# A change to a kernel

A Trainium2 kernel in Tile. Each change is traced through the code before it is run; then its result is given, and at the end why.

## The inputs

From the reference program:

~~~python
D_MODEL = 1024
BATCH = 1
SEQ = 2048
DEPTH = 1
DEC_BATCH = 8
DEC_SEQ = 16
PAST_LEN = 512
CHUNK = 64
HEAD_DIM = 64
N_FOX = 6
N_RWKV = 6
N_MEM = 4
W_FOX = N_FOX * HEAD_DIM
W_RWKV = N_RWKV * HEAD_DIM
W_MEM = N_MEM * HEAD_DIM
D_MIX = W_FOX + W_RWKV + W_MEM
N_MEM_TOK = 256
LORA_W = 32
LORA_A = 32
Q_BLOCK = 128
NORM_EPS = 1e-6
GN_EPS = 64e-5
FOX_COLS = 4 * W_FOX + N_FOX
RWKV_COLS = 4 * W_RWKV + LORA_W + LORA_A
MEM_COLS = 2 * W_MEM
N_IN = FOX_COLS + RWKV_COLS + MEM_COLS
kernel_name = "fox_rwkv7_memxattn_streaming_step"
_drawn_inputs = setup_inputs
def setup_inputs(seed: int = 0) -> dict:
    key = jax.random.key(seed)
    ks = iter(jax.random.split(key, 48))
    def nrm(shape, s=1.0):
        return s * jax.random.normal(next(ks), shape, jnp.float32)
    def gain(shape):
        return 1.0 + 0.05 * nrm(shape)
    return {
        "x_prompt": nrm((BATCH, SEQ, D_MODEL)),
        "x_sample": nrm((DEC_BATCH, DEC_SEQ, D_MODEL)),
        "mem_prompt": nrm((BATCH, N_MEM_TOK, D_MODEL)),
        "cache_fox_k": nrm((DEPTH, DEC_BATCH, PAST_LEN, N_FOX, HEAD_DIM)),
        "cache_fox_v": nrm((DEPTH, DEC_BATCH, PAST_LEN, N_FOX, HEAD_DIM)),
        "cache_fox_logf": jax.nn.log_sigmoid(2.0 + nrm((DEPTH, DEC_BATCH, PAST_LEN, N_FOX))),
        "cache_mem_k": nrm((DEPTH, DEC_BATCH, N_MEM_TOK, N_MEM, HEAD_DIM)),
        "cache_mem_v": nrm((DEPTH, DEC_BATCH, N_MEM_TOK, N_MEM, HEAD_DIM)),
        "state_rwkv": nrm((DEPTH, DEC_BATCH, N_RWKV, HEAD_DIM, HEAD_DIM), 0.3),
        "state_rwkv_shift": nrm((DEPTH, DEC_BATCH, 1, RWKV_COLS)),
        "norm_g": gain((DEPTH, D_MODEL)),
        "w_in": nrm((DEPTH, D_MODEL, N_IN), D_MODEL ** -0.5),
        "fox_q_g": gain((DEPTH, HEAD_DIM)),
        "fox_k_g": gain((DEPTH, HEAD_DIM)),
        "fox_b_f": 2.0 + 0.1 * nrm((DEPTH, N_FOX)),
        "rwkv_mu": jax.random.uniform(next(ks), (DEPTH, RWKV_COLS), jnp.float32, 0.1, 0.9),
        "rwkv_w0": -0.5 + 0.5 * nrm((DEPTH, W_RWKV)),
        "rwkv_w_up": nrm((DEPTH, LORA_W, W_RWKV), 0.3 * LORA_W ** -0.5),
        "rwkv_a0": 0.1 * nrm((DEPTH, W_RWKV)),
        "rwkv_a_up": nrm((DEPTH, LORA_A, W_RWKV), 0.5 * LORA_A ** -0.5),
        "rwkv_k_k": 0.85 + 0.05 * nrm((DEPTH, W_RWKV)),
        "rwkv_k_a": gain((DEPTH, W_RWKV)),
        "rwkv_r_k": 0.1 * nrm((DEPTH, W_RWKV)),
        "rwkv_gn_w": gain((DEPTH, W_RWKV)),
        "rwkv_gn_b": 0.01 * nrm((DEPTH, W_RWKV)),
        "mem_norm_g": gain((DEPTH, D_MODEL)),
        "w_mem_kv": nrm((DEPTH, D_MODEL, 2 * W_MEM), D_MODEL ** -0.5),
        "mem_q_g": gain((DEPTH, HEAD_DIM)),
        "mem_k_g": gain((DEPTH, HEAD_DIM)),
        "w_out": nrm((DEPTH, D_MIX, D_MODEL), D_MIX ** -0.5),
    }
def setup_inputs(seed=0):
    import zlib
    import numpy as np
    out = dict(_drawn_inputs(seed))
    spreads = {}
    factors = {'cache_fox_logf': 3.513,
     'fox_q_g': 21.475,
     'rwkv_k_k': 89.248,
     'rwkv_gn_w': 4.286,
     'rwkv_gn_b': 34.599,
     'mem_q_g': 21.369}
    for name, (base, spread) in spreads.items():
        noise = np.random.default_rng([zlib.crc32(name.encode()), seed]).standard_normal(out[name].shape)
        drawn = base * np.exp(spread * noise) if base else spread * noise
        out[name] = __import__('jax').numpy.asarray(drawn.astype(out[name].dtype))
    for name, factor in factors.items():
        out[name] = (out[name] * factor).astype(out[name].dtype)
    return out
~~~

## The kernel

This version passes the check below. Parts that the changes do not touch are left out, as marked.

~~~python
import collections
import math
from contextlib import ExitStack
import concourse.bass as bass
import concourse.tile as tile
from concourse import mybir
from concourse._compat import with_exitstack
F32 = mybir.dt.float32
F32R = mybir.dt.float32r
BF16 = mybir.dt.bfloat16
AF = mybir.ActivationFunctionType
ALU = mybir.AluOpType
# ... lines 13 to 22 left out
PMB, PSB, PB, ZB, GRP, LAG, NKB, BIG, POB, PTB = 2, 2, 14, 2, 4, 1, 4, 8, 1, 3
# ... lines 24 to 45 left out
def kernel_body(ctx: ExitStack, tc: tile.TileContext, I: dict, O: dict):
    nc = tc.nc
    V, S, G, PE, SY = nc.vector, nc.scalar, nc.gpsimd, nc.tensor, nc.sync
    VG = G if VGP else V
    def mm(out, lhsT, rhs, start=True, stop=True):
        PE.matmul(out, lhsT, rhs, start=start, stop=stop, skip_group_check=True)
    def tt(e, out, a, b, op):
        e.tensor_tensor(out=out, in0=a, in1=b, op=op)
    def stt(out, a, s, b, op0, op1):
        V.scalar_tensor_tensor(out=out, in0=a, scalar=s, in1=b, op0=op0, op1=op1)
    def ts(e, out, a, s1, s2, op0, op1):
        e.tensor_scalar(out=out, in0=a, scalar1=s1, scalar2=s2, op0=op0, op1=op1)
    def bc(ap, shape):
        while len(ap.shape) < len(shape):
            ap = ap.unsqueeze(len(ap.shape))
        return ap.to_broadcast(shape)
    M, A_, SUB, MAX = ALU.mult, ALU.add, ALU.subtract, ALU.max
# ... lines 63 to 77 left out
    ident = ct("ident", [128, 128])
    SY.dma_start(ident, I["ident"])
# ... lines 80 to 100 left out
    with ExitStack() as p1:
        c1 = pools(p1, "c1")
        rv = pools(p1, "rv")
# ... lines 104 to 117 left out
        vh = c1t("vh", [128, 24])
        HW0, HA0, NKK, HKK, HKA, OHKA, GW5, GB5 = 0, 3, 6, 9, 12, 15, 18, 21
        for dst, src, s1, s2 in ((HW0, V_W0, 0.5, 0.0), (HA0, V_A0, 0.5, 0.0), (NKK, V_KK, -1.0, 0.0),
                                 (HKK, V_KK, 0.5, 0.0), (HKA, V_KA, 0.5, 0.0), (OHKA, V_KA, -0.5, 1.0),
                                 (GW5, V_GNW, 0.5, 0.0), (GB5, V_GNB, 0.5, 0.0)):
            ts(V, vh[:, dst:dst + 3], vec[:, src:src + 3], s1, s2, M, A_)
# ... lines 124 to 134 left out
        WX = [c1t(f"WX_{j}", [128, 8 * 65], F32, ce) for j in range(1)]
        XT = [c1t(f"XT_{j}", [128, 8, 64], F32, ce) for j in range(2)]
        for j in range(2):
            G.memset(XT[j], 0.0)
        AD = c1t("AD", [128, 8, 128])
        G.memset(AD, 0.0)
        inv_d = [dt(f"inv{j}_d", [16, 4160]) for j in range(2)]
        for x in inv_d:
            SY.dma_start(x.rearrange("a b -> (a b)").rearrange("(p c) -> p c", c=1024), AD[0:65].rearrange("p c t -> p (c t)"))
        first16 = c1t("first16", [128, 1])
        pj = pools(p1, "pj", bufs=3, space=bass.MemoryType.PSUM)
        pg = pools(p1, "pg", bufs=2, space=bass.MemoryType.PSUM)
# ... lines 147 to 189 left out
        def prep_x(tok0, n, xtok, xT, gcol, tiles=None, between=lambda: None):
# ... lines 191 to 197 left out
            for t0, t1 in ((0, 2), (2, 5)) if first else ((0, nt),):
                c0, c1 = 128 * t0, 128 * t1
                if first:
                    m = c1 - c0
                    sqs = [rv.tile([128, 8, 256], F32, tag="gm", name="xsq", bufs=2)] if not t0 else [
                        rv.tile([128, 5, 384], F32, tag="gm", name="xsq", bufs=2), rv.tile([128, 3, 384], F32, tag="su", name="xsq2")]
                    pq = ps.tile([128, 512], F32, tag="ra", name="pq")
                    if not t0:
                        threes = [ws.tile([128, 2, 4, 256], F32, tag="hl", name="xraw").rearrange("p x a b -> p (x a b)")[
                            :, 0:1920].rearrange("p (k c) -> p k c", k=3) for _ in range(2)]
                        threes += [rv.tile([128, 1, 640], F32, tag=t_, name="xraw") for t_ in ("bk", "bt")]
# ... lines 209 to 231 left out
                for t in range(t0, t1):
                    mm(pb[:, 128 * t - c0:128 * t - c0 + 128], rsq[:, t:t + 1].to_broadcast([128, 128]), ident)
# ... lines 234 to 236 left out
                for k in range(KC):
# ... lines 238 to 243 left out
                    for r_, o, a, b in cuts:
                        stt(raw[:, a:b], raw[:, a:b], vec[:, gcol + k:gcol + k + 1], r_[:, a - o:b - o], M, M)
# ... lines 246 to 250 left out
        def shifted(source, m, ci, blocks, it, key):
            xs = (rv if key in "gv" else rw).tile([128, 513], F32, tag="xsk" if key == "l" else "xs" + key, name="xs" + key,
# ... lines 253 to 256 left out
            for off, n in blocks:
# ... lines 258 to 260 left out
                stt(xs[:m, off:off + npr], out[:m, :npr], om, xs[:m, off:off + npr], M, A_)
                if it == 3:
                    S.copy(sho[:m, ci, 8:9], out[:m, npr - 1:npr])
                if off + n > 512:
                    sp = out[:m, npr:n].rearrange("p (s t) -> p s t", t=16)
                    S.copy(sho[:m, ci, 0:8], sp[:, :, 15])
                    xss = (rv if key in "gv" else rw).tile([128, 128], F32, tag="xssk" if key == "l" else "xss" + key, name="xss" + key, bufs=3)
                    x3 = xss[:m, :].rearrange("p (s t) -> p s t", t=16)
                    S.activation(x3[:, :, 1:16], sp[:, :, 0:15], AF.Identity, scale=mu)
                    G.tensor_copy(x3[:, :, 0], shp[:m, ci, :])
                    stt(x3, sp, om, x3, M, A_)
            if it < 3:
                G.tensor_copy(carry[:m, ci:ci + 1], xs[:m, 512:513])
            return xs[:m, 0:512], xss
        def lora_in(sb, blocks, it):
            def turned_(off, n):
                pt = pj.tile([128, 512], F32, tag="pj", name="plo")
                for t in range(n // 128):
                    PE.transpose(pt[0:64, 128 * t:128 * t + 128], sb[:, off // 128 + t, :], ident)
                return pt
            xs, xss = shifted(turned_, 64, 12, blocks, it, "l")
            for src, off, n in ((xs, 0, 512), (xss, 512, 128)):
                if src is None:
                    continue
                for j in range(2):
                    tmp = rw.tile([32, 512], F32, tag=("e1", "e3")[j], name="ltmp")[:, :n]
                    S.activation(tmp, src[32 * j:32 * j + 32, :n], AF.Identity if j else AF.Tanh)
                    hi = LW[0:32, j, off:off + n]
                    V.tensor_copy(hi, tmp)
                    V.tensor_copy(LW[64:96, j, off:off + n], hi.bitcast(F32))
                    tt(V, LW[32:64, j, off:off + n], tmp, hi.bitcast(F32), SUB)
        state = {"n": 0}
        quarters = [(0, 0), (1, 1), (0, 1), (1, 0)]
        def at(h, a=0):
            return slice(64 * (h ^ a), 64 * (h ^ a) + 64)
        def per_head(sq, nt):
            pss = ps.tile([128, 512], F32, tag="ra", name="pss")
            for t in range(nt):
                for j in range(2):
                    mm(pss[64 * j:64 * j + 64, t:t + nt + 1:nt], sq[:, 128 * t + 64 * j:128 * t + 64 * j + 64],
                       bones[:, 0:128:64].bitcast(F32))
            r = sm.tile([128, 8], F32, tag="inv", name="inv")[:, :2 * nt]
            V.tensor_copy(r, pss[:, :2 * nt])
            return r
        def spread(out, r, nt):
            n = 2 * nt
            pt = ps.tile([128, 512], F32, tag="ra", name="spt")
            PE.transpose(pt[0:n, 0:128], r, ident)
            rr = sm.tile([8, 128], F32, tag="spr", name="spr", bufs=1)[:n]
            S.copy(rr, pt[0:n, 0:128])
            sp_d = dt("sp_d", [8, 128], bufs=4)
            SY.dma_start(sp_d[:n], rr)
            for h in range(2):
                SY.dma_start(out[at(h)], sp_d[nt * h:nt * h + nt].rearrange("t p -> (t p)").partition_broadcast(64))
        def rwkv_in(p, k, r, v, g, sample, tok0):
            n, seg, nseg, nch = (128, 16, 8, 2) if sample else (512, 64, 8, 8)
            j = state["n"] % 2
            state["n"] += 1
            ar, xtb, nt = AR0[j], XT[j], n // 128
            lo_ = 512 if sample else 0
            seg3 = lambda ap: ap.rearrange("p (s t) -> p s t", t=seg)
            ch3 = lambda ap: ap.rearrange("p (c t) -> p c t", t=64)
            col = lambda base: vh[:, base + p:base + p + 1]
            t_ = {}
            for nm in ("e1", "e2", "e3", "e5"):
                t_[nm] = rw.tile([128, 512], F32, tag=nm, name=nm)[:, :n]
            e1, e2, e3, e5 = (t_[x] for x in ("e1", "e2", "e3", "e5"))
            iw = e2
            S.activation(ar[:, 1, :n], k, AF.Square, scale=vec[:, V_KK + p:V_KK + p + 1])
            inv = per_head(ar[:, 1, :n], nt)
            V.tensor_scalar_max(inv, inv, 1e-24)
            V.reciprocal(inv, inv)
            zw = ps.tile([128, 512], F32, tag="ra", name="zw")
            mm(zw[:, :n], WUP[:, 0, 128 * p:128 * (p + 1)], LW[:, 0, lo_:lo_ + n])
            S.activation(e1, zw[:, :n], AF.Tanh, bias=col(HW0), scale=0.5)
            za = ps.tile([128, 512], F32, tag="ra", name="za")
            mm(za[:, :n], WUP[:, 1, 128 * p:128 * (p + 1)], LW[:, 1, lo_:lo_ + n])
            S.activation(e3, za[:, :n], AF.Tanh, bias=col(HA0), scale=0.5)
            S.activation(e5, g, AF.Tanh, scale=0.5)
            gt = g
            stt(gt, e5, 1.0, g, A_, M)
            ts(V, e1, e1, 0.5, 0.5, M, A_)
            V.tensor_tensor_scan(e2, reset[:, 512:640] if sample else reset[:, 0:512], e1, 0.0, M, A_)
            wx = WX[0][:, :nseg * (seg + 1)].rearrange("p (s t) -> p s t", t=seg + 1)
            V.memset(wx[:, :, 0:1], 1.0)
            S.activation(wx[:, :, 1:seg + 1], seg3(e2), AF.Exp, scale=-C0)
# ... lines 347 to 371 stand in the diff
            pbn = ps.tile([128, 512], F32, tag="ra", name="pbn")
            eh = rw.tile([128, 512], F32R, tag="e2", name="eh")[:, :n]
            el = rw.tile([128, 512], F32R, tag="e3", name="el")[:, :n]
            S.copy(eh, e1)
            tt(G, el, e1, eh.bitcast(F32), SUB)
            mm(pbn[:, :n], bones, eh, stop=False)
            mm(pbn[:, :n], bones, el, start=False)
            bv = rv.tile([128, 512], F32, tag="bv", name="bv", bufs=2)[:, :n]
# ... lines 380 to 391 stand in the diff
            for t in range(1, 15):
                w = tmp[:nl, :t * (15 - t)].rearrange("p (a b) -> p a b", b=15 - t)
                tt(V, w, bc(yt[:, 0:t, t:t + 1], [nl, t, 15 - t]),
                   yt[:, t:t + 1, t + 1:].to_broadcast([nl, t, 15 - t]), M)
                tt(V, yt[:, 0:t, t + 1:], yt[:, 0:t, t + 1:], w, A_)
            V.memset(yt.rearrange("p a b -> p (a b)")[:, 0:256:17], 1.0)
            SY.dma_start(diagonal(inv_d[j]), yt)
            for h in range(2):
                for q in (0, 32):
                    SY.dma_start(xd[64 * h + q:64 * h + q + 32, :nch], rows_of(inv_d[j], h)[q:q + 32, :, q:q + 32])
            return p, sample, n, nch, tok0, ar, xtb, xd, gm, wc, gt, bv, bk, v
        def rwkv_mid(p, sample, n, nch, tok0, ar, xtb, xd, gm, wc, gt, bv, bk, v):
            ch3 = lambda ap: ap.rearrange("p (c t) -> p c t", t=64)
            if sample:
                for h in range(2):
                    V.memset(xtb[64 * h:64 * h + 32, :nch, 32:64], 0.0)
            else:
# ... lines 409 to 419 stand in the diff
                        qq = slice(32 * q, 32 * q + 32)
                        mm(gp[qq, 8 + c, :], g1[qq, c, :], xd[qq, c, :])
                stt(xd[:, :, 16:32], gp[:, 8:16, 16:32], first16, xd[:, :, 16:32], M, A_)
                V.transpose(xt_, xd)
# ... lines 424 to 430 stand in the diff
                    for a in (0, 64):
                        mm(gp[a:a + 32, 8 + c, :], g1[a + 32:a + 64, c, :], xd[a + 32:a + 64, c, :])
                for a in (0, 64):
                    S.copy(xtb[a:a + 32, :, 32:64], gp[a:a + 32, 8:16, :])
            for q in range(4):
                qq = slice(32 * q, 32 * q + 32)
                S.copy(xtb[qq, :nch, 32 * (q % 2):32 * (q % 2) + 32], xd[qq, :nch, :])
            if sample:
                for h in range(2):
                    V.tensor_copy(gm[at(h), h, :nch, 0:64], ch3(ar[at(h), 0, :n]))
            for a in range(2):
                if sample:
                    for c in range(nch):
                        z = bk[:, c, a, :].rearrange("p (s t) -> p s t", t=16)
                        tt(G, z, z, bc(wc[:, 4 * c:4 * c + 4], [128, 4, 16]), M)
                else:
                    tt(G, bk[:, :, a, :], bk[:, :, a, :], bc(wc, [128, 8, 64]), M)
            bt = rv.tile([128, 2, 8, 64], F32, tag="bt", name="bt")
            two = rv.tile([128, 2, 1024], F32, tag="su", name="su")
            if sample:
                sS, um_so = (two[:, j].rearrange("p (c h s v) -> p c h s v", c=2, h=2, s=4) for j in range(2))
                uv = rv.tile([128, 2, 2, 64], F32, tag="x1", name="sU")
                for h in range(2):
                    for c in range(2):
                        SY.dma_start(sS[64 * h:64 * h + 64, c, h, :, :],
                                     I["stateT"][4 * c:4 * c + 4, 2 * p + h].rearrange("s k v -> k s v"))
            else:
# ... lines 458 to 488 stand in the diff
        def rwkv_scan(p, sample, n, nch, tok0, ar, xtb, gm, bt, wc, gt, bv, su):
            ch3 = lambda ap: ap.rearrange("p (c t) -> p c t", t=64)
            if sample:
                sS, uv, um_so = su
                um, so = um_so[:, 0], um_so[:, 1]
                py = ps.tile([128, 8, 64], F32, tag="sc", bufs=2, name="sy")
                m4 = seqm.unsqueeze(2).to_broadcast([128, 4, 64])
                for c in range(nch):
                    sc = ps.tile([128, 8, 64], F32, tag="sc", bufs=2, name="sc")
                    pp_, pS = (sc[:, a:a + 4, :].rearrange("p a b -> p (a b)") for a in (0, 4))
                    for h in range(2):
                        mm(pp_[at(h)], gm[:, h, c, 0:64], sS[:, c, h])
                    pb = sm.tile([128, 64], F32, tag="pb", name="pb_")
                    w = sm.tile([128, 4, 64], F32, tag="w4", name="w4", bufs=1)
                    tt(V, w, pp_.rearrange("p (s v) -> p s v", v=64), m4, M)
                    V.tensor_reduce(out=pb, in_=w.rearrange("p s v -> p v s"), op=A_, axis=AX.X)
                    pu = sc[:, 0, :]
                    for h in range(2):
                        mm(pu[at(h)], xtb[at(h), c, :], pb[at(h)])
                    for h in range(2):
                        (V.tensor_copy if h else S.copy)(uv[at(h), h, c, :], pu[at(h)])
                    for h in range(2):
                        tt(V, um[:, h], uv[:, h, c, :].unsqueeze(1).to_broadcast([128, 4, 64]), m4, M)
                    for h in range(2):
                        mm(pS[at(h)], bt[:, h, c, :], um[:, h])
                    for h in range(2):
                        rr = at(h)
                        w = sm.tile([128, 4, 64], F32, tag="w4", name="w4b", bufs=1)
                        tt(V, w[rr], sS[rr, c, h, :, :], bc(wc[rr, 4 * c:4 * c + 4], [64, 4, 64]), M)
                        tt(V, so[rr, c], w[rr], pS[rr].rearrange("p (s v) -> p s v", v=64), A_)
                    for h in range(2):
                        mm(py[at(h), c, :], uv[:, h, c, :], gm[:, h, c, 64:128])
                    for h in range(2):
                        for s in range(4):
                            mm(py[at(h), c, 16 * s:16 * s + 16], sS[at(h), c, h, s, :],
                               ar[at(h), 1, 64 * c + 16 * s:64 * c + 16 * s + 16], start=False)
                return p, sample, n, nch, tok0, gt, bv, py, so
            uv, zr = su
            za = rv.tile([128, 8, 64], F32, tag="za", name="za")
            for c0 in range(0, 8, 4):
                pz = pg.tile([128, 4, 2, 64], F32, tag="gr", bufs=2, name="pz")
                for c in range(4):
                    for h in range(2):
# ... lines 532 to 549 stand in the diff
                    mm(pS[at(h), c, :], bt[:, h, c, :], uv[:, h, c, :], start=c == 0)
            py = ps.tile([128, 8, 64], F32, tag="sc", bufs=2, name="sy")
            for c in range(8):
                for h in range(2):
                    mm(py[at(h), c, :], uv[:, h, c, :], gm[:, h, c, 64:128], start=c == 0)
            st = rv.tile([128, 8, 64], F32, tag="st", name="st")
            cur, states = ST[:, p, :], []
            for c in range(8):
                states.append(cur)
                mm(pS[:, c, :], AD[:, c, :], cur, start=False)
                dst = st[:, c, :]
                stt(dst, cur, wc[:, c:c + 1], pS[:, c, :], M, A_)
                cur = dst
            for c in range(8):
                for h in range(2):
                    mm(py[at(h), c, :], states[c][at(h)], ya[at(h), c, :], start=False)
            G.tensor_copy(ST[:, p, :], cur)
            return p, sample, n, nch, tok0, gt, bv, py, None
        def rwkv_out(p, sample, n, nch, tok0, gt, bv, py, so):
            nt = n // 128
            two = rv.tile([128, 2, 512], F32, tag="bt", name="yd")
            ysb, sq = two[:, 0, :n], two[:, 1, :n]
            S.copy(ysb, py.rearrange("p c t -> p (c t)")[:, :n])
            yc = pg.tile([128, 512], F32, tag="gr", bufs=2, name="yc")[:, :n]
            mm(yc, centre, ysb)
            S.activation(sq, yc, AF.Square)
            S.copy(ysb, yc)
            r = per_head(sq, nt)
            rsqrt_small(r, r, 2 * nt, 1.0 / 64, GN_EPS)
            spread(sq, r, nt)
            stt(ysb, ysb, vh[:, GW5 + p:GW5 + p + 1], sq, M, M)
            stt(bv, bv, vh[:, GB5 + p:GB5 + p + 1], ysb, A_, A_)
            tt(V, bv, bv, gt, M)
            SY.dma_start(o_d[384 + 128 * p:384 + 128 * (p + 1), tok0:tok0 + n], bv)
            if sample:
                for c in range(2):
                    pt = pg.tile([128, 512], F32, tag="gr", bufs=2, name="pst")
                    for s in range(4):
                        PE.transpose(pt[0:64, 128 * s:128 * s + 128], so[:, c, s, :], ident)
                    sst = rv.tile([64, 4, 2, 64], F32, tag="gm", name="sst", bufs=2)
                    S.copy(sst, pt[0:64, :].rearrange("p (s h k) -> p s h k", h=2, k=64))
                    for h in range(2):
                        SY.dma_start(O["rs_s"][4 * c:4 * c + 4, 2 * p + h].rearrange("s v k -> v s k"), sst[:, :, h, :])
        GAIN = {"q": qg8[:, 0, :], "m": qg8[:, 1, :], "k": gains[:, 0, :], "K": gains[:, 1, :], "v": None, "V": None}
        def rows(ap, t0, nt):
            return ap[128 * t0:128 * (t0 + nt)].rearrange("(t p) c -> p t c", p=128)
        def targets(what, t, nt):
            if what in "KV":
                return [rows(x, t, nt) for x in ((mk_d, O["mk_p"]) if what == "K" else (mv_d, O["mv_p"]))]
            r = [rows({"q": q_d, "k": k_d, "v": v_d, "m": mq_d}[what], t, nt)]
            if what in "kv":
                r.append(rows(O[f"f{what}_s"], 0, 1) if t == 16 else rows(O[f"f{what}_p"], t, nt))
            return r
        def normed(o_, whats):
            nt, nh = o_.shape[1], o_.shape[2]
            sq = sm.tile([128, 8, 64], F32, tag="nsq", name="nsq", bufs=1)[:, :nt * nh]
            s4 = sq.rearrange("p (t h) d -> p t h d", h=nh)
            S.activation(s4, o_, AF.Square)
            r_ = sm.tile([128, 8], F32, tag="nr", name="nr")[:, :nt * nh]
            V.tensor_reduce(out=r_, in_=sq, op=A_, axis=AX.X)
            rsqrt_small(r_, r_, nt * nh, 1.0 / 64, EPS)
            tt(V, s4, o_, bc(r_.rearrange("p (t h) -> p t h", h=nh), [128, nt, nh, 64]), M)
            if len(set(whats)) == 1:
                whats = whats[:1]
            n = nh // len(whats)
            for j, w in enumerate(whats):
                tt(G, o_[:, :, n * j:n * j + n], s4[:, :, n * j:n * j + n],
                   GAIN[w].unsqueeze(1).unsqueeze(1).to_broadcast([128, nt, n, 64]), M)
        def put(out, parts, t0):
            nt, n = out.shape[1], len(parts)
            o_ = sm.tile([128, 512], F32, tag="qk", name="qk")[:, :128 * nt * n].rearrange("p (t c) -> p t c", t=nt)
            h4 = lambda ap: ap.rearrange("p t (h d) -> p t h d", d=64)
            whats = [w for w, _ in parts]
            S.copy(o_, out)
            n = sum(GAIN[w] is not None for w in whats)
            if n:
                normed(h4(o_[:, :, :128 * n]), whats[:n])
            spans_ = [(0, 2, parts[0])] if len(parts) == 2 and parts[1] == (whats[0], parts[0][1] + 128) else [
                (j, 1, x) for j, x in enumerate(parts)]
            for j, m, (w, c) in spans_:
# ... lines 630 to 649 left out
        def first_wide(hl, xk, nt, t0):
            sb = sm.tile([128, 512], F32, tag="gth", name="lsb")[:, :64 * nt].rearrange("p (t c) -> p t c", c=64)
            for a, m, out in token_major(hl, xk, nt, 198):
                t = 16 if a == 4 else t0 + a
                S.copy(sb[:, a:a + m], out[:, :, 128:192])
                tt(V, fl[:, t:t + m, :], out[:, :, 192:198], bf_b.unsqueeze(1).to_broadcast([128, m, 6]), A_)
                put(out[:, :, 0:128], [("m", 128)], t)
            return sb
        def gate(hl, c, dst, xk, blocks, tok0):
            for off, nb in blocks:
# ... lines 660 to 662 left out
                stt(th, th, 1.0, out[:, :nb], A_, M)
# ... lines 664 to 675 left out
        def constants():
# ... lines 677 to 682 left out
            stt(centre, bones.bitcast(F32), -1.0 / 64, ident, M, A_)
# ... lines 684 to 691 left out
        def forget():
# ... lines 693 to 705 left out
            for d_ in (15, 13, 11, 9, 7, 5, 3):
                stt(w[2], w[2], 1.0 / d_, w[1], A_, M)
            stt(w[2], w[2], 1.0, w[0], A_, M)
            V.tensor_scalar_min(lf, flf, 0.0)
            stt(lf, w[2], -2.0, lf, M, A_)
# ... lines 711 to 715 left out
            mm(pc[:, 96:192], one1.to_broadcast([128, 128]), lf[:, 0:96])
# ... lines 717 to 726 left out
            PE.transpose(pn[0:96, 0:128], nck.rearrange("p h t -> p (h t)"), ident)
# ... lines 728 to 735 left out
        def memory_x():
            tiles = [rw.tile([128, 2, 256], F32R, tag=t_, name="xm") for t_ in ("e1", "e2", "e3", "e5", "xsk", "xsr")]
            tiles.append(rv.tile([128, 2, 256], F32R, tag="xsg", name="xm", bufs=2))
            tiles.append(rv.tile([128, 2, 256], F32R, tag="bv", name="xm", bufs=2))
            memx.extend(prep_x(0, 256, I["mem"], I["memT"], V_MG, tiles))
        def last_columns():
            V.memset(sho[64:128, 12, :], 0.0)
            for c0 in range(0, 13, 4):
                cn = min(4, 13 - c0)
                pt = ps.tile([128, 512], F32, tag="ra", name="psh")
                for c in range(cn):
                    PE.transpose(pt[0:9, 128 * c:128 * c + 128], sho[:, c0 + c, :], ident)
# ... lines 748 to 760 left out
        for it in range(4):
# ... lines 762 to 780 left out
            for p in range(3):
                finish()
                cols = {}
                for two in ((("k", RW + 384, 3), ("r", RW, 0)), (("v", RW + 768, 6), ("g", RG, 9))):
                    hl = wd_load(*((c0 + 128 * p, 128) for _, c0, _ in two))
                    for j, (key, _, ci) in enumerate(two):
# ... lines 787 to 813 left out
        pt = ps.tile([128, 512], F32, tag="ra", name="pst")
        for p in range(3):
            PE.transpose(pt[0:64, 128 * p:128 * p + 128], ST[:, p, :], ident)
        sst = rv.tile([64, 6, 64], F32, tag="gm", name="sstp", bufs=2)
        S.copy(sst, pt[0:64, 0:384].rearrange("p (h k) -> p h k", k=64))
        SY.dma_start(O["rs_p"].rearrange("h v k -> v h k"), sst)
    with ExitStack() as p2:
# ... lines 821 to 840 left out
        S.copy(idr, ident)
        twos = c2t("twos", [128, 128])
        for j in range(4):
            jj = slice(32 * j, 32 * j + 32)
            ts(V, twos[jj].rearrange("p (a b) -> p a b", b=32), ident[jj, jj].unsqueeze(1).to_broadcast([32, 4, 32]), 2.0, None,
# ... lines 846 to 867 left out
        def turned_in(src, n):
            t_ = c2.tile([128, 4, 128], F32, tag="tok", name="tok", bufs=3)[:, :n // 128]
            SY.dma_start(t_, src.rearrange("(t p) c -> p t c", p=128))
            pt = qa.tile([128, 512], F32, tag="pt", bufs=PTB, name="pt")
            for t in range(n // 128):
                PE.transpose(pt[:, 128 * t:128 * t + 128], t_[:, t, :], ident)
# ... lines 874 to 877 left out
        def fox_keys(U, hp):
            cs = slice(128 * hp, 128 * hp + 128)
            U["K1"], U["K2"], U["vt"] = [], [], []
            def block(g0):
# ... lines 882 to 884 left out
                k1 = [at.tile([128, 512], F32R, tag="K1", name="K1", **more) for _ in range(2)]
                k2 = [at.tile([128, 512], F32R, tag="K2", name="K2", **more) for _ in range(2)]
# ... lines 887 to 908 left out
        def queries(U, q, qsrc, qb, hp, fox):
# ... lines 910 to 928 left out
            def fox_max(h, t, c0, nk):
                n = min(512, nk - c0)
                pm = (qb_.tile([128, 512], F32, tag="pm", name="pm", bufs=PMB) if hp or qb else
                      qa.tile([128, 512], F32, tag="pt", bufs=PTB, name="pm"))
                mm(pm[:, :n], q["Q1"][h][:, 128 * t:128 * t + 128], U["K1"][c0 // 512][h][:, :n])
                to = q["mx"][:, h, t, c0 // 512:c0 // 512 + 1]
                if c0 + n == nk:
                    V.tensor_tensor_reduce(out=pm[:, :n], in0=pm[:, :n], in1=mneg[:, 512 - n:], scale=1.0,
                                           scalar=-3.0e38, op0=A_, op1=MAX, accum_out=to)
                else:
                    V.tensor_reduce(out=to, in_=pm[:, :n], op=MAX, axis=AX.X)
            def mem_max(h, t):
                pm = qb_.tile([128, 512], F32, tag="pm", name="pm", bufs=PMB)
                for j in range(2):
                    mm(pm[:, 256 * j:256 * j + 256], q["Q1"][h][:, 128 * (t + j):128 * (t + j) + 128],
                       U["K1"][0][h])
                V.tensor_reduce(out=q["mx"][:, h, t:t + 2, 0], in_=pm.rearrange("p (t k) -> p t k", k=256), op=MAX,
# ... lines 946 to 958 left out
                pr = qa.tile([128, 512], F32, tag="pt", bufs=PTB, name="pr")
# ... lines 960 to 972 left out
        def attend(U, q, qb, hp, fox, gsrc, dst):
# ... lines 974 to 994 left out
            def values(kts):
# ... lines 996 to 1003 left out
                if kts[-1] == last - 1:
                    R["ob"] = lt.tile([128, 512], F32, tag="ob", name="ob")
                    S.copy(R["ob"], po)
                    if dst is None:
                        R["pd"] = qa.tile([128, 512], F32, tag="pt", bufs=PTB, name="pd")
                        for h in range(2):
                            mm(R["pd"][64 * h:64 * h + 64], one1.to_broadcast([128, 64]), R["z"][:, h])
# ... lines 1011 to 1018 left out
            def ending():
# ... lines 1020 to 1023 left out
                stt(R["ob"], rb, 0.5, R["ob"], M, M)
                U["ob"] = R["ob"]
            def sums():
# ... lines 1027 to 1031 left out
                pz = qa.tile([128, 512], F32, tag="pt", bufs=PTB, name="pz")
                mm(pz[:, 0:32], twos, zs)
                rc = wk.tile([32, 2, 32], F32, tag="rc", name="rc")
                V.reciprocal(rc[:, 0], pz[0:32, 0:32])
# ... lines 1036 to 1047 left out
        def sample(fox, hp):
# ... lines 1049 to 1053 left out
            def load():
# ... lines 1055 to 1067 left out
                pt = qa.tile([128, 512], F32, tag="pt", bufs=PTB, name="pt3")
                for j in range(1 + fox):
                    PE.transpose(pt[:, 128 * j:128 * j + 128], qt[:, j, :], ident)
# ... lines 1071 to 1088 left out
            def soft(h):
                hh, rr = 2 * hp + h, slice(64 * h, 64 * h + 64)
                pS = qb_.tile([128, 512], F32, tag="pm", name="pS3", bufs=PMB)
# ... lines 1092 to 1095 left out
                if fox:
                    V.tensor_tensor_reduce(out=sb[:, 0:512], in0=pS, in1=R["nbp"][:, h, :], scale=1.0, scalar=-3.0e38,
                                           op0=A_, op1=MAX, accum_out=st[:, 0:1])
                    pN = qb_.tile([128, 512], F32, tag="pm", name="pN3", bufs=PMB)
                    dg = R["D", h][:, 1920:2048]
                    ts(V, dg, ident, ncn_c[:, hh:hh + 1], None, M, ALU.bypass)
                    mm(pN[:, 0:128], R["qk"][rr, 0, :], R["qk"][rr, 1, :], stop=False)
                    mm(pN[:, 0:128], one1.to_broadcast([128, 128]), dg, start=False)
# ... lines 1104 to 1113 left out
            def turn(h):
                PT = R["PT", h] = (R["D", h][:, 1280:1920] if fox else R["D", h][:, 384:640]).rearrange("p (a b) -> p a b", b=128)
                for g0 in range(0, nall // 128, 4):
                    gn = min(4, nall // 128 - g0)
                    pt = qa.tile([128, 512], F32, tag="pt", bufs=PTB, name="pt3b")
                    for t in range(gn):
                        PE.transpose(pt[:, 128 * t:128 * t + 128], R["sb"][:, 128 * (g0 + t):128 * (g0 + t) + 128], ident)
                    S.copy(PT[:, g0:g0 + gn, :], pt[:, :128 * gn].rearrange("p (a b) -> p a b", b=128))
            def values():
                po = qa.tile([128, 512], F32, tag="pt", bufs=PTB, name="po3")
# ... lines 1124 to 1132 left out
                stt(R["gt"], po[:, 0:128], 0.5, R["gt"], M, M)
# ... lines 1134 to 1137 left out
            for h in range(2):
                r += [lambda f=f, h=h: f(h) for f in (masked, soft, turn)]
# ... lines 1140 to 1147 left out
        def out_weights(ks):
# ... lines 1149 to 1155 left out
            return W, [lambda k=k: load(k) for k in ks]
        def project(W, ks, t, xsrc, dst):
            n = len(ks)
            ts_ = slice(128 * t, 128 * t + 128)
            def load():
                ot = lt.tile([128, 3, 128], F32, tag="ot", name="ot", bufs=1)[:, :n]
                for a, k in enumerate(ks):
                    if a == 0 or k != ks[a - 1] + 1:
                        m = next((b for b in range(a + 1, n) if ks[b] != ks[b - 1] + 1), n) - a
# ... lines 1165 to 1170 left out
            def half(j):
                xt, oh = W["x", t], W["o", t]
                js = slice(512 * j, 512 * j + 512)
                py = qa.tile([128, 512], F32, tag="pt", bufs=PTB, name="py")
                for k in range(n):
                    for a, b in ((0, 0), (0, 1), (1, 0)):
                        mm(py, oh[:, a, k, :], W[ks[k]][:, b, js],
# ... lines 1178 to 1182 left out
        def project_last(W, held):
# ... lines 1184 to 1196 left out
            def split():
                ohs["held"] = hl = [lp.tile([128, 512], F32R, tag="P", name="hl", bufs=PB) for _ in range(2)]
                S.copy(hl[0], held["ob"])
                tt(V, hl[1], held["ob"], hl[0].bitcast(F32), SUB)
            def half(t, j, last):
                y, js = ys[t // 2][:, t % 2], slice(512 * j, 512 * j + 512)
                ks = (2,) if last else (1,)
                oh = [x[:, 128 * t:128 * t + 128] for x in ohs["held"]] if last else [ohs[t][:, a, 0, :] for a in range(2)]
                py = qa.tile([128, 512], F32, tag="pt", bufs=PTB, name="py")
                for k in ks:
                    for a, b in ((0, 0), (0, 1), (1, 0)):
                        mm(py, oh[a], W[k][:, b, js],
                           start=k == ks[0] and a + b == 0, stop=k == ks[-1] and a == 1)
# ... lines 1210 to 1223 left out
        for hp in range(2):
            samples += sample(False, hp)
        others = sum((sample(True, hp) for hp in range(3)), [])
# ... lines 1227 to 1248 left out
        at, mix = 0, []
# ... lines 1250 to 1254 left out
        for j, (_, main, nend) in enumerate(units):
# ... lines 1256 to 1276 left out
        for *_, f in mix:
            f()
    _arrange(nc, tc, pools)
_SEEN = {"PE": 55, "DVE": 35, "Activation": 35, "Pool": 80, "SP": 60}
# ... lines 1281 to 1295 left out
    def __call__(self, ctx, name, bufs=1, space=None):
# ... lines 1297 to 1302 left out
def _free(dims):
    n = 1
    for _, k in dims[1:]:
# ... lines 1306 to 1310 left out
        at = [off]
# ... lines 1312 to 1345 left out
class _Op:
    def __init__(self, i, eng):
# ... lines 1348 to 1353 left out
        if eng == "PE":
# ... lines 1355 to 1415 left out
def _program(nc):
# ... lines 1417 to 1419 left out
    history, deps, tiles, tile = {}, [], [], {}
    for k, i in enumerate(ins):
        use, dep = _touched(i), {}
# ... lines 1423 to 1438 left out
        tiles.append(sorted({n for _, n, t, _, _ in use if t is not None}))
    return ins, eng, cost, deps, tiles, tile
def _visits(prog):
    ins, eng, cost, deps, tiles, tile = prog
    node, nodes, run = [0] * len(ins), [], None
    for k, e in enumerate(eng):
        c = cost[k]
        if e == "PE" and c.plain and c.shape != (128, 128):
# ... lines 1447 to 1464 left out
        elif e == "PE":
            run = None
        node[k] = len(nodes)
        nodes.append(run if run is not None and run[0] == k and e == "PE" else [k])
# ... lines 1469 to 1482 left out
class _Array:
# ... lines 1484 to 1497 left out
    def run(self, c, ready):
        s, _ = self.starts(c, ready)
# ... lines 1500 to 1513 left out
class _Problem:
    def __init__(self, prog, runs, over):
        self.ins, self.eng, self.cost, deps, tiles, self.tile = prog
# ... lines 1517 to 1519 left out
        self.of = of = [self.eng[m[0]] for m in nodes]
        self.before = before = [sorted({node[j] for k in m for j in deps[k]} - {x}) for x, m in enumerate(nodes)]
        self.used = used = [sorted({n for k in m for n in tiles[k]}) for m in nodes]
        self.succ, self.soft, self.need = [[] for _ in nodes], [[] for _ in nodes], [len(d) for d in before]
# ... lines 1524 to 1537 left out
        self.after = [sorted({q for n in used[x] for q in over.get(pool[n], ())}) for x in range(count)]
        self.spent = [self.length([self.cost[k] for k in m], e) for m, e in zip(nodes, of)]
        self.below, gate = [0] * count, {}
        for x in range(count - 1, -1, -1):
            tail = 150 if of[x] == "PE" else 0
# ... lines 1543 to 1547 left out
    def seen(a, b):
        return (0 if a == "PE" else 15) if a == b != "SP" else _SEEN[b]
    @staticmethod
    def length(c, e):
        if e != "PE":
# ... lines 1553 to 1559 left out
    def emitted(self, weight):
        at, rank = 0, []
        for x in range(self.count):
            at += self.spent[x] if self.of[x] == "PE" else _STEP
# ... lines 1564 to 1568 left out
def _schedule(p, rank, stay, loose=()):
    nodes, cost, of, used, tile, pool, count = p.nodes, p.cost, p.of, p.used, p.tile, p.pool, p.count
# ... lines 1571 to 1573 left out
    free = dict.fromkeys(("PE", "DVE", "Activation", "Pool", "SP"), 0)
    array, held = _Array(), {"DVE": [], "Pool": []}
    ready, end, done, start = [0] * count, [0] * count, [False] * count, [0] * count
    released, alive, pooled, wire, base, order, why = {}, set(), {}, 0, 0, [], [[] for _ in nodes]
    cand = {e: [x for x in range(count) if not need[x] and of[x] == e] for e in free}
    def possible(x):
# ... lines 1580 to 1584 left out
        for n in used[x]:
            if n not in alive:
# ... lines 1587 to 1591 left out
                if n not in fresh:
                    if tag.rsplit("_", 2)[0] not in loose or len(free_at[tag]) <= j + 1:
# ... lines 1594 to 1596 left out
    while len(order) < count:
# ... lines 1598 to 1600 left out
        for e, xs in cand.items():
            b = None
            for x in xs:
# ... lines 1604 to 1606 left out
                if e == "PE":
# ... lines 1608 to 1619 left out
        _, _, x, e, s, r = best
# ... lines 1621 to 1639 left out
        elif e == "PE":
# ... lines 1641 to 1662 left out
        for z, t in [(z, s + 1) for z in p.soft[x]] + [(z, end[x] + p.seen(e, of[z])) for z in p.succ[x]]:
            ready[z] = max(ready[z], t if e != "PE" or of[z] != "PE" else s + 1)
# ... lines 1665 to 1669 left out
    for x in reversed(order):
        e = of[x]
        for j in p.before[x]:
            late[j] = min(late[j], late[x] - (1 if of[j] == e == "PE" else end[j] - start[j] + p.seen(of[j], e)))
        for j, at in why[x]:
            late[j] = min(late[j], late[x] - (at - start[j]))
    return total, start, late
def _arrange(nc, tc, pools):
    prog = _program(nc)
    runs = _visits(prog)
    p = _Problem(prog, runs, _overlaps(pools, prog[-1]))
    found = []
    for w, stay in _TRIES:
        rank = p.emitted(w)
        for _ in range(_AGAIN):
# ... lines 1685 to 1687 left out
    _, start = min(found, key=lambda x: x[0])
    at = {}
# ... lines 1690 to 1699 left out
    nc.cur_bb.bb.instructions = out + sorted(part, key=lambda x: at[x.name])
# ... lines 1701 to 1713 left out
def _layout(a):
# ... lines 1715 to 1749 left out
    out["ident"] = np.eye(128, dtype=f)
    it, tt = np.meshgrid(i % 64, i % 64, indexing="ij")
    causal = np.where(i[None, :] < 64, it < tt, it <= tt)
    same = it // 16 == tt // 16
# ... lines 1754 to 1778 left out
def kernel(**inputs):
# ... lines 1780 to 1783 left out
    return tuple(r.results[0][f"out_{n}"].reshape(s) for (n, _), s in zip(_OUTS, _SHAPES))
~~~

## The check

Each version is built for the chip and then run in the instruction-level simulator with its race detector on. The run must end, and the outputs must be finite and agree with the reference within bounds. A version can fail by a data race, a semaphore race, a deadlock, NaN or inf, wrong values, a read of memory that it has not written, or a refusal by the build. The simulator fills memory that was never written with NaN and refuses most reads of bytes that still belong to an earlier tile. Tile gives a tile its slot at its first write; tiles of one tag take their slots in the order in which the code first writes them, while other ready work may be reordered; a deadlock over slots is found when the kernel is built.

## Change 1, to the kernel above

~~~diff
--- before.py
+++ after.py
@@ -347,25 +347,41 @@
             S.activation(iw, e2, AF.Exp, scale=C0)
             wc = sm.tile([128, 8], F32, tag="wc", name="wc")
             V.tensor_copy(wc, wx[:, :, seg])
-            stt(seg3(ar[:, 0, :n]), seg3(k), col(NKK), wx[:, :, 0:seg], M, M)
+            gm = rv.tile([128, 2, 8, 128], F32, tag="gm", name="gm", bufs=2)
+            na = ar[:, 0, :n] if sample else gm[:, 0, 0:4, :].rearrange("p c t -> p (c t)")
+            stt(seg3(na), seg3(k), col(NKK), wx[:, :, 0:seg], M, M)
             spread(ar[:, 1, :n], inv, nt)
-            tt(V, ar[:, 0, :n], ar[:, 0, :n], ar[:, 1, :n], M)
+            if sample:
+                tt(V, na, na, ar[:, 1, :n], M)
+            else:
+                e4 = lambda ap, e: ap.rearrange("p (c e t) -> p c e t", e=2, t=64)[:, :, e, :]
+                for e in range(2):
+                    tt(V, e4(ar[:, 0, :], 1 - e), e4(na, e), e4(ar[:, 1, :], e), M)
             tt(V, seg3(ar[:, 1, :n]), seg3(r), wx[:, :, 1:seg + 1], M)
             ts(G, e5, e3, col(HKA), col(OHKA), M, A_)
             tt(G, e5, k, e5, M)
             stt(e3, e3, 1.0, iw, A_, M)
             bk = rv.tile([128, 8, 2, 64], F32, tag="bk", name="bk")
-            stt(bk[:, :nch, 0, :], ch3(k), vh[:, HKK + p:HKK + p + 1], ch3(e3), M, M)
-            tt(V, bk[:, :nch, 1, :], ch3(e5), ch3(iw), M)
+            if sample:
+                bs, ks, c4 = bk[:, :nch, 0, :], bk[:, :nch, 1, :], ch3
+            else:
+                b4 = bk.rearrange("p (c e) s t -> p c (e s) t", e=2)
+                bs, ks, c4 = b4[:, :, 1:3, :], b4[:, :, 0:4:3, :], lambda ap: ap.rearrange("p (c e t) -> p c e t", e=2, t=64)
+            stt(bs, c4(k), vh[:, HKK + p:HKK + p + 1], c4(e3), M, M)
+            tt(V, ks, c4(e5), c4(iw), M)
             tt(G, e1, r, e5, M)
             S.activation(e1, e1, AF.Identity, scale=vec[:, V_RK + p:V_RK + p + 1])
-            gm = rv.tile([128, 2, 8, 128], F32, tag="gm", name="gm", bufs=2)
+            blocks_ = ar.rearrange("p a (c t) -> p (a c) t", t=64)
             for c0 in range(0, nch, 4):
                 cn = min(4, nch - c0)
                 gp = [pg.tile([128, 4, 128], F32, tag="gr", bufs=2, name=f"gr{h}") for h in range(2)]
                 for c in range(c0, c0 + cn):
                     for h, a in quarters:
-                        mm(gp[h][at(h, a), c - c0, :], bk[at(h), c, a, :], ar[at(h), :, 64 * c:64 * c + 64])
+                        if sample:
+                            mm(gp[h][at(h, a), c - c0, :], bk[at(h), c, a, :], ar[at(h), :, 64 * c:64 * c + 64])
+                        else:
+                            o = c ^ 1
+                            mm(gp[h][at(a), c - c0, :], bk[at(h), c, a, :], blocks_[at(h), o:9 + c:8 + c - o, :])
                 for h in range(2):
                     tt(V, gm[:, h, c0:c0 + cn, :], gp[h][:, :cn, :],
                        maskG[:, 1 if sample else 0, :].unsqueeze(1).to_broadcast([128, cn, 128]), M)
@@ -380,12 +396,14 @@
             stt(bv, pbn[:, :n], 0.5, v, M, M)
             nl = 8 * nch
             xd = rv.tile([128, 8, 32], F32, tag="xd", name="xd", bufs=2)
-            rows_of = lambda t, h: t[nch * h:nch * h + nch, 0:4096].rearrange("c (r x) -> r c x", x=64)
+            rows_of = lambda t, h: (t[nch * h:nch * h + nch, 0:4096] if sample else t[1 - h:16:2, 0:4096]).rearrange(
+                "c (r x) -> r c x", x=64)
+            gmk = gm.rearrange("p h c x -> p (h c) x")
             diagonal = lambda t: t[:2 * nch].rearrange("a b -> (a b)").rearrange("(k z) -> k z", z=1040)[
                 :, 0:1024].rearrange("k (i x) -> k i x", x=64)[:, :, 0:16]
             ld = dt("ld", [16, 4160], bufs=2)
             for h in range(2):
-                SY.dma_start(rows_of(ld, h), gm[at(h), h, :nch, 0:64])
+                SY.dma_start(rows_of(ld, h), gm[at(h), h, :nch, 0:64] if sample else gmk[at(h), 1 - h::2, 0:64])
             yt = rw.tile([64, 16, 16], F32, tag="yt", name="yt")[:nl]
             SY.dma_start(yt, diagonal(ld))
             tmp = rw.tile([64, 56], F32, tag="ytmp", name="ytmp")
@@ -409,11 +427,12 @@
                 xt_ = rv.tile([128, 8, 32], F32, tag="x1", name="x1")
                 g1 = rv.tile([128, 8, 32], F32, tag="g1", name="g1")
                 V.transpose(xt_, xd)
+                gmk = gm.rearrange("p h c x -> p (h c) x")
                 gp = pg.tile([128, 16, 32], F32, tag="gr", bufs=2, name="gw")
                 for c in range(nch):
                     for q in range(4):
                         qq = slice(32 * q, 32 * q + 32)
-                        mm(gp[qq, c, :], gm[qq, q // 2, c, 32 * (q % 2):32 * (q % 2) + 32], xt_[qq, c, :])
+                        mm(gp[qq, c, :], gmk[qq, 2 * c + 1 - q // 2, 32 * (q % 2):32 * (q % 2) + 32], xt_[qq, c, :])
                 S.copy(g1, gp[:, 0:8, :])
                 for c in range(nch):
                     for q in range(4):
@@ -424,7 +443,7 @@
                 gp = pg.tile([128, 16, 32], F32, tag="gr", bufs=2, name="gx")
                 for c in range(nch):
                     for a in (0, 64):
-                        mm(gp[a + 32:a + 64, c, :], gm[a:a + 32, a // 64, c, 32:64], xt_[a:a + 32, c, :])
+                        mm(gp[a + 32:a + 64, c, :], gmk[a:a + 32, 2 * c + 1 - a // 64, 32:64], xt_[a:a + 32, c, :])
                 for a in (0, 64):
                     S.copy(g1[a + 32:a + 64], gp[a + 32:a + 64, 0:8, :])
                 for c in range(nch):
@@ -458,31 +477,42 @@
                 uv = two[:, 0].rearrange("p (h c v) -> p h c v", h=2, v=64)
                 zr = two[:, 1].rearrange("p (c a v) -> p c a v", a=2, v=64)
             turn = lambda to, src, h: mm(to, src, ident[at(h), at(h)])
-            pv = pg.tile([128, 8, 64], F32, tag="gr", bufs=2, name="pvt")
-            if not sample:
-                pa = pg.tile([128, 8, 64], F32, tag="gr", bufs=2, name="pat")
-            for c in range(nch):
-                for h in range(2):
-                    turn(pv[at(h, 1), c, :], v[at(h), 64 * c:64 * c + 64], h)
-                    if not sample:
-                        turn(pa[at(h), c, :], ar[at(h), 0, 64 * c:64 * c + 64], h)
-            for h in range(2):
-                S.copy(uv[at(h, 1), h], pv[at(h, 1), :nch])
-                if sample:
-                    S.copy(sS[at(h, 1), :, h], uv[at(h, 1), h].unsqueeze(2).to_broadcast([64, 2, 4, 64]))
-            if not sample:
-                S.copy(zr[:, :, 0, :], pa)
-                pm = pg.tile([128, 8, 64], F32, tag="gr", bufs=2, name="pmv")
+            if sample:
+                pv = pg.tile([128, 8, 64], F32, tag="gr", bufs=2, name="pvt")
                 for c in range(nch):
                     for h in range(2):
-                        mm(pm[at(h), c, :], gm[at(h, 1), h, c, 0:64], uv[at(h, 1), h, c, :])
+                        turn(pv[at(h, 1), c, :], v[at(h), 64 * c:64 * c + 64], h)
+                for h in range(2):
+                    S.copy(uv[at(h, 1), h], pv[at(h, 1), :nch])
+                    S.copy(sS[at(h, 1), :, h], uv[at(h, 1), h].unsqueeze(2).to_broadcast([64, 2, 4, 64]))
+                pt = [pg.tile([128, 8, 64], F32, tag="gr", bufs=2, name="pbt") for _ in range(2)]
+                for c in range(nch):
+                    for h, a in quarters:
+                        turn(pt[h][at(h, a), c, :], bk[at(h), c, a, :], h)
+                for h in range(2):
+                    S.copy(bt[:, h, :nch], pt[h][:, :nch])
+            else:
+                byh = lambda ap: ap.rearrange("p c (h v) -> p h c v", h=2)
+                pv = pg.tile([128, 4, 128], F32, tag="gr", bufs=2, name="pvt")
+                for c in range(4):
+                    PE.transpose(pv[:, c, :], v[:, 128 * c:128 * c + 128], ident)
+                for e in range(2):
+                    S.copy(uv[at(e), :, e::2, :], byh(pv)[at(e)])
+                pa = pg.tile([128, 4, 128], F32, tag="gr", bufs=2, name="pat")
+                for c in range(4):
+                    PE.transpose(pa[:, c, :], ar[:, 0, 128 * c:128 * c + 128], ident)
+                S.copy(zr[:, :, 0, :].rearrange("p (h c) v -> p h c v", h=2), byh(pa))
+                pm = pg.tile([128, 8, 64], F32, tag="gr", bufs=2, name="pmv")
+                for c in range(4):
+                    for h in range(2):
+                        for e in range(2):
+                            mm(pm[at(1 - e), 4 * h + c, :], gm[at(e), h, 2 * c + e, 0:64], uv[at(e), h, 2 * c + e, :])
                 V.tensor_copy(zr[:, :, 1, :], pm)
-            pt = [pg.tile([128, 8, 64], F32, tag="gr", bufs=2, name="pbt") for _ in range(2)]
-            for c in range(nch):
-                for h, a in quarters:
-                    turn(pt[h][at(h, a), c, :], bk[at(h), c, a, :], h)
-            for h in range(2):
-                S.copy(bt[:, h, :nch], pt[h][:, :nch])
+                for c0 in range(0, 8, 4):
+                    pt = pg.tile([128, 4, 128], F32, tag="gr", bufs=2, name="pbt")
+                    for c in range(4):
+                        PE.transpose(pt[:, c, :], bk[:, c0 + c].rearrange("p s t -> p (s t)"), ident)
+                    S.copy(bt[:, :, c0:c0 + 4, :], byh(pt))
             if sample:
                 return p, sample, n, nch, tok0, ar, xtb, gm, bt, wc, gt, bv, (sS, uv, um_so)
             return p, sample, n, nch, tok0, ar, xtb, gm, bt, wc, gt, bv, (uv, zr)
@@ -532,18 +562,20 @@
                         mm(pz[at(h), c], xtb[at(h), c0 + c, :], zr[at(h), c0 + c])
                 S.copy(za[:, c0:c0 + 4], pz[:, :, 0, :])
                 for h in range(2):
-                    (V.tensor_copy if h else S.copy)(uv[at(h), h, c0:c0 + 4], pz[at(h), :, 1, :])
+                    (V.tensor_copy if h else S.copy)(uv[at(h), c0 // 4, 1 - h::2, :], pz[at(h), :, 1, :])
             ya = rv.tile([128, 8, 64], F32, tag="ya", name="ya")
+            pz = [pg.tile([128, 2, 4, 64], F32, tag="gr", bufs=2, name="pa") for _ in range(2)]
             for a in range(2):
-                pz = pg.tile([128, 8, 64], F32, tag="gr", bufs=2, name="pa")
                 for c in range(8):
+                    u = at(1 - c % 2)
                     for h in range(2):
-                        mm(pz[at(h), c, :], za[at(h), c, :], gm[at(h), h, c, 64:128] if a else bt[at(h), h, c, :])
-                if a:
-                    tt(V, ya, pz, ch3(ar[:, 1, :n]), A_)
-                else:
-                    for h in range(2):
-                        S.copy(AD[at(h), :, at(h)], pz[at(h)])
+                        mm(pz[c % 2][at(h), a, c // 2, :], za[u, 4 * h + c // 2, :],
+                           gm[u, h, c, 64:128] if a else bt[u, h, c, :])
+            for e in range(2):
+                for h in range(2):
+                    S.copy(AD[at(h), e::2, at(h)], pz[e][at(h), 0])
+            for e in range(2):
+                tt(V, ya[:, e::2, :], pz[e][:, 1], ch3(ar[:, 1, :n])[:, e::2, :], A_)
             pS = ps.tile([128, 8, 64], F32, tag="sc", bufs=2, name="sc")
             for c in range(8):
                 for h in range(2):
~~~

### Trace

1. The hunks.
- Hunk 1: `gm` is declared earlier; its `[:, 0, 0:4, :]` becomes scratch `na`; `ar[:, 0]` is written with chunk pairs swapped; `bk` gets views `bs`, `ks`; the prompt Gram matmul gets `at(a)` and a strided `blocks_` operand.
- Hunk 2: `rows_of` uses rows `1-h:16:2`; the `ld` store reads `gmk[at(h), 1-h::2]`.
- Hunks 3 and 4: `gmk` index `2*c+1-q//2` and `2*c+1-a//64` in the `gw` and `gx` matmuls.
- Hunk 5: the sample branch keeps its code; the prompt branch uses full transposes into `pv`, `pa`, `pt` (tag `gr`, 2 slots) and a new `pm` layout.
- Hunk 6: new `uv` destination; two `pz` tiles by chunk parity; new writes of `AD` and `ya`.

2. Scratch `na`. `gm[:, 0, 0:4, :]` is 4×128 = 512 contiguous floats, all written by `stt(seg3(na), ...)` before `e4(na, e)` reads them. The later `tt(V, gm[:, h, c0:c0 + cn, :], ...)` overwrites them, and it depends on matmuls that read `ar[:, 0]`, the product of `na`. Chunk 2c+e lands at position 2c+1-e, that is chunk^1; both e together fill 512 columns. Input `ar[:, 1]` and output `ar[:, 0]` are disjoint. `gm` takes its slot earlier, and its tag is shared with `xsq` and `sst`; the call order in lines 762 to 813 is left out.

3. The `bk` views. `b4` has shape [128, 4, 4, 64], third index 2e+s. `bs = b4[:, :, 1:3]` is (even, s=1) and (odd, s=0). `ks = 0:4:3` is (even, s=0) and (odd, s=1). Even chunks hold k in slot 0 and b in slot 1; odd chunks the reverse. All four entries are written.

4. Operand shapes of the `bk` writes. Is `stt(bs, c4(k), ..., c4(e3), M, M)` legal with four dimensions? `bs` has steps 256, 64, 1 with counts 4, 2, 64; the inner two merge into 128 contiguous elements, so every operand has an equivalent form with two free dimensions. `ks` has steps 256, 192, 1 and does not merge; it goes to `tensor_tensor`. The Trainium skill, "DVE: scalar operands, raw-bit mode, write accounting and state across instructions", names a layout with three 3-D patterns, which covers three free dimensions. For `scalar_tensor_tensor` with three free dimensions as written the Trainium skill does not say; this stays a residual risk, not a finding.

5. Gram matmuls. `blocks_` has 16 blocks if `ar` is [128, 2, 512]; its declaration is left out. c=0: o=1, slice 1:9:7 gives 1 and 8. c=1: o=0, slice 0:10:9 gives 0 and 9. c=6: 7:15:7 gives 7 and 14. c=7: 6:16:9 gives 6 and 15. Each pair is (na of chunk c, r of chunk c). The output rows are `at(a)`, so `gm[:, h, c]` has b rows at `at(1 - c%2)` and k rows at `at(c%2)`. `gp[h]` is written only from row tile `at(h)`, one bank per row tile. The mask comes from `i % 64`, the same in both halves by the printed lines.

6. Inverse layout. `gmk` index is 8h'+c. `gmk[at(h), 1-h::2]` entry i is index 2i+1-h: head i//4, chunk 2(i%4)+1-h. For h=0 these are odd chunks, whose b rows are at `at(0)`; for h=1 even chunks, b rows at `at(1)`. Row 2i+1-h of `ld` receives it; the two h cover rows 0 to 15. `diagonal` walks all 16 rows, and `xd[at(h), i]` is read back through the same `rows_of`. So `xd` and `xtb` at (half h, entry i) belong to index 2i+1-h.

7. Hunks 3 and 4. q=0,1 give index 2c+1 on partitions 0 to 63; q=2,3 give 2c on 64 to 127; c=7 gives 15 and 14, in range. This equals the map of step 6, also for a=0 and a=64. Row and column tiles are unchanged.

8. Scaling of `bk` by `bc(wc, [128, 8, 64])` is per chunk for both slots, so the slot swap does not matter.

9. `pv`. Transposing 128 columns puts token t of chunk 2c+e on partition 64e+t, heads along columns. `uv[at(e), :, e::2, :]` receives v of chunk 2c+e at `at(e)`, the k-row half of step 5. Each `gr` tile here is 4×128×4 = 2048 bytes, one bank. The Trainium skill, "PSUM — Partial Sum Buffer", states that packed transposes are fine since nothing accumulates.

10. `pa`. Column block c holds position 2c (chunk 2c+1) then position 2c+1 (chunk 2c). So half h' of `zr[:, 4h+c, 0]` is head h, chunk 2c+1-h'. By step 6, entry i=4h+c at half h' is head h, chunk 2c+1-h'. They agree.

11. `pm`. Chunk 2c+e has k rows and v at `at(e)`; the result goes to `at(1-e)`, entry 4h+c, which by step 6 is chunk 2c+1-(1-e) = 2c+e. Do two row tiles collide in one bank? The same PSUM page warns of row tiles writing one bank × quadrant. Row tile e writes only partitions `at(1-e)`, so the quadrants differ. All 8 entries in both halves are written once before `V.tensor_copy(zr[:, :, 1, :], pm)`.

12. `bt`. Transposing `bk[:, c]` puts slot s on `at(s)`: b on `at(1 - c%2)`, k on `at(c%2)`, as in `gm`. Both c0 groups fill `bt`. Each `gr` tile is evacuated right after its writes, so two slots suffice.

13. Scan, first loop. `pz[at(h), c]` is entry c0+c: head c0//4, chunk 2c+1-h. `uv[at(h), c0//4, 1-h::2]` puts u at half h for chunks of parity 1-h, the b half. Step 9 wrote half h for parity h. `uv` is now complete, without overlap.

14. Second loop. `za[u, 4h + c//2]` with u = 1-c%2 is chunk 2(c//2)+c%2 = c, head h, and `gm[u, h, c]`, `bt[u, h, c]` are b rows. `pz[0]` is written only from row tile `at(1)`, `pz[1]` only from `at(0)`. Each tile is 2×4×64×4 = 2048 bytes. Every matmul starts and stops alone, so cleared bits lose no sum. Both tiles are live together and take both `gr` slots; their readers need only `AD`, `ya` and `ar`, and `gp` already forms such a pair. `AD[at(h), e::2, at(h)]` and `ya[:, e::2]` cover all eight chunks. The two trailing lines at 545 and 546 are the old `AD` copy replaced in the diff.

15. `pS` and `py` contract `bt`, `uv`, `gm` over all 128 partitions, with b against u and k against v in each parity. The sample path keeps the old layouts of `ar`, `bk`, `gm`.

16. Weighing. Every index map agrees, and every new read has a writer. Residual risks are the four-dimensional `stt(bs, ...)` at build and the earlier `gm` slot. The riskiest new access is `pm`, written from two row tiles in one bank, closed by its destination `pm[at(1 - e), ...]`. The version should pass.

Verdict before the run: it passes the check (chance of passing: 66 in 100).

### Result

The version passed the check. It also gave the right result on a Trainium2 chip.

## Why change 1 passed

A near version failed with a data race:

~~~text
PsumBankConflict: PSUM bank conflict (core 0): PE WRITE(pa_1706) and the earlier PE WRITE(pa_1706) both use PSUM bank 4, partitions 0-31, and nothing orders them: the earlier instruction is PE instruction #960 and engine PE is only synchronized with PE instructions through #948. PSUM collision: two Tensor Engine matmuls from different row tiles (stationary operands at SBUF partitions 64 and 0, tiling mode 64x64) write the same PSUM bank quadrant (partitions 0-63 and 0-63) without ordering. The PE array runs different row tiles of one tiling mode concurrently; on trn2 this is NRT error 1004 (PSUM_COLLISION) at 4 or more fp32 columns per matmul and silently wrong sums at 1-2 columns.
[cut]
~~~

From that version to this one:

~~~diff
--- before.py
+++ after.py
@@ -565,15 +565,16 @@
                     (V.tensor_copy if h else S.copy)(uv[at(h), c0 // 4, 1 - h::2, :], pz[at(h), :, 1, :])
             ya = rv.tile([128, 8, 64], F32, tag="ya", name="ya")
+            pz = [pg.tile([128, 2, 4, 64], F32, tag="gr", bufs=2, name="pa") for _ in range(2)]
             for a in range(2):
-                pz = pg.tile([128, 8, 64], F32, tag="gr", bufs=2, name="pa")
                 for c in range(8):
                     u = at(1 - c % 2)
                     for h in range(2):
-                        mm(pz[at(h), c, :], za[u, 4 * h + c // 2, :], gm[u, h, c, 64:128] if a else bt[u, h, c, :])
-                if a:
-                    tt(V, ya, pz, ch3(ar[:, 1, :n]), A_)
-                else:
-                    for h in range(2):
-                        S.copy(AD[at(h), :, at(h)], pz[at(h)])
+                        mm(pz[c % 2][at(h), a, c // 2, :], za[u, 4 * h + c // 2, :],
+                           gm[u, h, c, 64:128] if a else bt[u, h, c, :])
+            for e in range(2):
+                for h in range(2):
+                    S.copy(AD[at(h), e::2, at(h)], pz[e][at(h), 0])
+            for e in range(2):
+                tt(V, ya[:, e::2, :], pz[e][:, 1], ch3(ar[:, 1, :n])[:, e::2, :], A_)
             pS = ps.tile([128, 8, 64], F32, tag="sc", bufs=2, name="sc")
             for c in range(8):
~~~

The change swaps b and k rows by chunk parity. In the scan's second loop the stationary operand `za[u, 4 * h + c // 2, :]` therefore starts at partition 64 for even chunks and at partition 0 for odd chunks (`u = at(1 - c % 2)`), while the output partitions follow `at(h)`. In the passing kernel before the change both followed `at(h)`, so each quadrant had a single row tile.

The near version kept one tile per `a`, `pz[at(h), c, :]`. For h=0, chunk 0 (row tile 64) and chunk 1 (row tile 0) both write partitions 0-63 of one bank. This matches the message: tile `pa`, stationary operands at partitions 64 and 0, mode 64x64. Output partitions 0-63 mean h=0, and stationary partitions 64 and 0 mean chunks of opposite parity; the message does not say which two chunks.

The rule is in the message and in the Trainium skill, "PSUM — Partial Sum Buffer": two TensorE writes from different row tiles of one tiling mode into one bank and quadrant, without ordering, collide.

The line that keeps it right is `mm(pz[c % 2][at(h), a, c // 2, :], ...)` with two tiles of 2×4×64×4 = 2048 bytes, one bank each. `pz[0]` is written only from row tile `at(1)`, `pz[1]` only from `at(0)`. `pm` holds both row tiles in one bank but on disjoint quadrants through `at(1 - e)`; the check and the chip run accepted this.

The trace in hindsight. Step 14 decided it: each `pz` tile is written from one row tile, the very property the near version lacked. Step 16 ranked `pm` as riskiest, while the near run failed on the `pa` tile. Step 14's remark on lines 545 and 546 holds: the diff removes those two lines. Steps 2 and 5 rested on left-out lines (call order, shape of `ar`, `maskG`). The result settles step 4's doubt: `stt(bs, ...)` builds. It also settles the earlier `gm` slot.

To carry over. When a layout change makes a matmul's stationary partitions differ from its output partitions, list for each PSUM tile the row tile that writes each bank and quadrant. Two row tiles of one tiling mode on the same quadrant of one bank need ordering between them or separate PSUM tiles.
